# Layer-0 attention phase: modulation items moved behind the last gate projection with re-timed y chunks, and the weight combination split between VectorE and GpSimdE

A Trainium2 kernel in Tile, reviewed for correctness before it was run.

## The reference

~~~python
import math
import jax, jax.numpy as jnp
from jax import lax
import numpy as np
D_MODEL = 1024
BATCH = 1
SEQ = 256
DEPTH = 2
DEC_BATCH = 1
DEC_SEQ = 1024
PAST_LEN = 256
GRID_W = 64
N_MIXERS = 2
MIX_WIDTH = D_MODEL
DA_HEADS = 8
DA_DH = 64
DA_DV = 2 * DA_DH
DA_IN = 2 * DA_HEADS * 2 * DA_DH + DA_HEADS * DA_DV + MIX_WIDTH
MLA_HEADS = 8
MLA_Q_LORA = 384
MLA_KV_LORA = 256
MLA_NOPE = 128
MLA_ROPE = 64
MLA_DV = 128
MLA_IN = MLA_Q_LORA + MLA_KV_LORA + MLA_ROPE + MIX_WIDTH
ROPE_THETA = 10000.0
NORM_EPS = 1e-6
Q_BLOCK = 128
kernel_name = 'diffmla_prefix_diffusion_step'
F32 = jnp.float32
def rmsnorm(x, g):
    xf = x.astype(F32)
    y = xf * lax.rsqrt(jnp.mean(xf * xf, axis=-1, keepdims=True) + NORM_EPS)
    return (y * g.astype(F32)).astype(x.dtype)
def axial_rope(n_tokens, dim):
    rows = n_tokens // GRID_W
    row = jnp.repeat(jnp.arange(rows), GRID_W).astype(F32)
    col = jnp.tile(jnp.arange(GRID_W), rows).astype(F32)
    n_freq = dim // 4
    inv = ROPE_THETA ** (-jnp.arange(n_freq, dtype=F32) / n_freq)
    ang = jnp.concatenate([row[:, None] * inv, col[:, None] * inv], axis=-1)
    return jnp.cos(ang), jnp.sin(ang)
def apply_rope(x, cos, sin):
    shape = (cos.shape[0],) + (1,) * (x.ndim - 3) + (cos.shape[-1],)
    cos = cos.reshape(shape)
    sin = sin.reshape(shape)
    xf = x.astype(F32)
    half = x.shape[-1] // 2
    x1, x2 = xf[..., :half], xf[..., half:]
    out = jnp.concatenate([x1 * cos - x2 * sin, x1 * sin + x2 * cos], axis=-1)
    return out.astype(x.dtype)
def ada_mod(cond, w, b):
    m = jax.nn.silu(cond) @ w + b
    if m.ndim == 2:
        m = m[:, None, :]
    shift, scale, gate = jnp.split(m, 3, axis=-1)
    return shift, scale, gate
def map_query_blocks(fn, q):
    b, s = q.shape[0], q.shape[1]
    if s % Q_BLOCK != 0 or s <= Q_BLOCK:
        return fn(q)
    nb = s // Q_BLOCK
    qb = jnp.swapaxes(q.reshape((b, nb, Q_BLOCK) + q.shape[2:]), 0, 1)
    out = jnp.swapaxes(lax.map(fn, qb), 0, 1)
    return out.reshape((b, s) + out.shape[3:])
def diff_project(h, w_in):
    b, s = h.shape[:2]
    proj = h @ w_in
    nq = DA_HEADS * 2 * DA_DH
    q, k, v, gate = jnp.split(proj, [nq, 2 * nq, 2 * nq + DA_HEADS * DA_DV], axis=-1)
    q = q.reshape(b, s, DA_HEADS, 2, DA_DH)
    k = k.reshape(b, s, DA_HEADS, 2, DA_DH)
    v = v.reshape(b, s, DA_HEADS, DA_DV)
    return q, k, v, gate
def diff_attend(q, k, v, gate, lam, lam_init, g_sub):
    scale = DA_DH ** -0.5
    def block(qb):
        s = jnp.einsum('bqhcd,bkhcd->bhcqk', qb, k, preferred_element_type=F32) * scale
        p = jax.nn.softmax(s, axis=-1)
        w = p[:, :, 0] - lam * p[:, :, 1]
        return jnp.einsum('bhqk,bkhe->bqhe', w.astype(v.dtype), v)
    o = map_query_blocks(block, q)
    o = rmsnorm(o, g_sub) * (1.0 - lam_init)
    b, sq = o.shape[:2]
    return o.reshape(b, sq, MIX_WIDTH) * jax.nn.silu(gate)
def mla_project(h, w_in, g_qa, w_qb, g_kva):
    b, s = h.shape[:2]
    proj = h @ w_in
    q_a, kv_a, k_pe, gate = jnp.split(
        proj, [MLA_Q_LORA, MLA_Q_LORA + MLA_KV_LORA, MLA_Q_LORA + MLA_KV_LORA + MLA_ROPE], axis=-1)
    q = (rmsnorm(q_a, g_qa) @ w_qb).reshape(b, s, MLA_HEADS, MLA_NOPE + MLA_ROPE)
    c_kv = rmsnorm(kv_a, g_kva)
    return q, c_kv, k_pe, gate
def mla_rope(q, k_pe, cos, sin):
    q_pe = apply_rope(q[..., MLA_NOPE:], cos, sin)
    q = jnp.concatenate([q[..., :MLA_NOPE], q_pe], axis=-1)
    return q, apply_rope(k_pe, cos, sin)
def mla_attend(q, c_kv, k_pe, gate, w_kvb):
    b, sk = c_kv.shape[:2]
    kv = (c_kv @ w_kvb).reshape(b, sk, MLA_HEADS, MLA_NOPE + MLA_DV)
    k_nope, v = kv[..., :MLA_NOPE], kv[..., MLA_NOPE:]
    k = jnp.concatenate(
        [k_nope, jnp.broadcast_to(k_pe[:, :, None, :], (b, sk, MLA_HEADS, MLA_ROPE))], axis=-1)
    scale = (MLA_NOPE + MLA_ROPE) ** -0.5
    def block(qb):
        s = jnp.einsum('bqhd,bkhd->bhqk', qb, k, preferred_element_type=F32) * scale
        p = jax.nn.softmax(s, axis=-1)
        return jnp.einsum('bhqk,bkhe->bqhe', p.astype(v.dtype), v)
    o = map_query_blocks(block, q)
    sq = o.shape[1]
    return o.reshape(b, sq, MIX_WIDTH) * jax.nn.silu(gate)
def setup_inputs(seed: int = 0) -> dict:
    key = jax.random.key(seed)
    ks = iter(jax.random.split(key, 32))
    n_diff = (DEPTH + 1) // 2
    n_mla = DEPTH // 2
    def nrm(shape, scale=1.0):
        return jax.random.normal(next(ks), shape, F32) * scale
    def gain(shape):
        return 1.0 + nrm(shape, 0.05)
    return {
        'x_prompt': nrm((BATCH, SEQ, D_MODEL)),
        'x_sample': nrm((DEC_BATCH, DEC_SEQ, D_MODEL)),
        'cache_diff_k': nrm((DEC_BATCH, n_diff, PAST_LEN, DA_HEADS, 2, DA_DH)),
        'cache_diff_v': nrm((DEC_BATCH, n_diff, PAST_LEN, DA_HEADS, DA_DV)),
        'cache_mla_ckv': nrm((DEC_BATCH, n_mla, PAST_LEN, MLA_KV_LORA)),
        'cache_mla_kpe': nrm((DEC_BATCH, n_mla, PAST_LEN, MLA_ROPE)),
        'c': nrm((DEC_BATCH, D_MODEL)),
        'c_ctx': nrm((D_MODEL,)),
        'w_ada': nrm((DEPTH, D_MODEL, 3 * D_MODEL), 0.5 * D_MODEL ** -0.5),
        'b_ada': nrm((DEPTH, 3 * D_MODEL), 0.01),
        'g_pre': gain((DEPTH, D_MODEL)),
        'g_post': gain((DEPTH, D_MODEL)),
        'w_out': nrm((DEPTH, MIX_WIDTH, D_MODEL), MIX_WIDTH ** -0.5),
        'da_w_in': nrm((n_diff, D_MODEL, DA_IN), D_MODEL ** -0.5),
        'da_lam_q1': nrm((n_diff, DA_DH), 0.1),
        'da_lam_k1': nrm((n_diff, DA_DH), 0.1),
        'da_lam_q2': nrm((n_diff, DA_DH), 0.1),
        'da_lam_k2': nrm((n_diff, DA_DH), 0.1),
        'da_g_sub': gain((n_diff, DA_DV)),
        'mla_w_in': nrm((n_mla, D_MODEL, MLA_IN), D_MODEL ** -0.5),
        'mla_g_qa': gain((n_mla, MLA_Q_LORA)),
        'mla_w_qb': nrm((n_mla, MLA_Q_LORA, MLA_HEADS * (MLA_NOPE + MLA_ROPE)), MLA_Q_LORA ** -0.5),
        'mla_g_kva': gain((n_mla, MLA_KV_LORA)),
        'mla_w_kvb': nrm((n_mla, MLA_KV_LORA, MLA_HEADS * (MLA_NOPE + MLA_DV)), MLA_KV_LORA ** -0.5),
    }
def reference(x_prompt, x_sample, cache_diff_k, cache_diff_v, cache_mla_ckv, cache_mla_kpe,
              c, c_ctx, w_ada, b_ada, g_pre, g_post, w_out,
              da_w_in, da_lam_q1, da_lam_k1, da_lam_q2, da_lam_k2, da_g_sub,
              mla_w_in, mla_g_qa, mla_w_qb, mla_g_kva, mla_w_kvb):
    x_ctx = x_prompt
    x_lat = x_sample
    s_lat = x_lat.shape[1]
    rope_da = axial_rope(s_lat, DA_DH)
    rope_mla = axial_rope(s_lat, MLA_ROPE)
    st_dk, st_dv, st_ckv, st_kpe = [], [], [], []
    for i in range(DEPTH):
        j = i // N_MIXERS
        kind = i % N_MIXERS
        sh_c, sc_c, gt_c = ada_mod(c_ctx, w_ada[i], b_ada[i])
        sh_l, sc_l, gt_l = ada_mod(c, w_ada[i], b_ada[i])
        hc = rmsnorm(x_ctx, g_pre[i]) * (1.0 + sc_c) + sh_c
        hl = rmsnorm(x_lat, g_pre[i]) * (1.0 + sc_l) + sh_l
        if kind == 0:
            lam_init = 0.8 - 0.6 * math.exp(-0.3 * i)
            lam = (jnp.exp(jnp.sum(da_lam_q1[j].astype(F32) * da_lam_k1[j].astype(F32)))
                   - jnp.exp(jnp.sum(da_lam_q2[j].astype(F32) * da_lam_k2[j].astype(F32)))
                   + lam_init)
            qc, kc, vc, gc = diff_project(hc, da_w_in[j])
            st_dk.append(kc)
            st_dv.append(vc)
            oc = diff_attend(qc, kc, vc, gc, lam, lam_init, da_g_sub[j])
            ql, kl, vl, gl = diff_project(hl, da_w_in[j])
            ql = apply_rope(ql, *rope_da)
            kl = apply_rope(kl, *rope_da)
            kl = jnp.concatenate([kl, cache_diff_k[:, j]], axis=1)
            vl = jnp.concatenate([vl, cache_diff_v[:, j]], axis=1)
            ol = diff_attend(ql, kl, vl, gl, lam, lam_init, da_g_sub[j])
        else:
            qc, ckv_c, kpe_c, gc = mla_project(hc, mla_w_in[j], mla_g_qa[j], mla_w_qb[j], mla_g_kva[j])
            st_ckv.append(ckv_c)
            st_kpe.append(kpe_c)
            oc = mla_attend(qc, ckv_c, kpe_c, gc, mla_w_kvb[j])
            ql, ckv_l, kpe_l, gl = mla_project(hl, mla_w_in[j], mla_g_qa[j], mla_w_qb[j], mla_g_kva[j])
            ql, kpe_l = mla_rope(ql, kpe_l, *rope_mla)
            ckv_all = jnp.concatenate([ckv_l, cache_mla_ckv[:, j]], axis=1)
            kpe_all = jnp.concatenate([kpe_l, cache_mla_kpe[:, j]], axis=1)
            ol = mla_attend(ql, ckv_all, kpe_all, gl, mla_w_kvb[j])
        x_ctx = x_ctx + gt_c * rmsnorm(oc @ w_out[i], g_post[i])
        x_lat = x_lat + gt_l * rmsnorm(ol @ w_out[i], g_post[i])
    state_diff_k = jnp.stack(st_dk, axis=1)
    state_diff_v = jnp.stack(st_dv, axis=1)
    state_mla_ckv = jnp.stack(st_ckv, axis=1)
    state_mla_kpe = jnp.stack(st_kpe, axis=1)
    return (x_ctx, x_lat, state_diff_k, state_diff_v, state_mla_ckv, state_mla_kpe)
_drawn_inputs = setup_inputs
def setup_inputs(seed=0):
    import zlib
    import numpy as np
    out = dict(_drawn_inputs(seed))
    spreads = {}
    factors = {'cache_mla_kpe': 3.976,
     'b_ada': 2.78,
     'g_post': 2.84,
     'da_lam_q1': 200.0,
     'da_lam_k1': 2.86,
     'da_lam_q2': 2.905,
     'da_g_sub': 4.059,
     'mla_g_qa': 8.0}
    for name, (base, spread) in spreads.items():
        noise = np.random.default_rng([zlib.crc32(name.encode()), seed]).standard_normal(out[name].shape)
        drawn = base * np.exp(spread * noise) if base else spread * noise
        out[name] = __import__('jax').numpy.asarray(drawn.astype(out[name].dtype))
    for name, factor in factors.items():
        out[name] = (out[name] * factor).astype(out[name].dtype)
    return out
~~~

## The kernel before

This version passed the check below.

Parts that the change does not touch are left out, as marked.

~~~python
from contextlib import ExitStack
import concourse.bass as bass
import concourse.tile as tile
from concourse import mybir
from concourse.masks import make_identity
from concourse._compat import with_exitstack
F32 = mybir.dt.float32
F32R = mybir.dt.float32r
BF16 = mybir.dt.bfloat16
AF = mybir.ActivationFunctionType
ALU = mybir.AluOpType
AX = mybir.AxisListType
PSUM = bass.MemoryType.PSUM
DRAM = bass.MemoryType.DRAM
P = 128
D = 1024
KC = 8
H = 8
EPS = 1e-6
NPAIR = 5
CTXP = 4
class Ctx:
    pass
class Feeder:
    def __init__(self, gen):
        self.gen = gen
        self.done = 0.0
    def to(self, ns):
        while self.done < ns:
            v = next(self.gen, None)
            if v is None:
                return
            self.done += v
class Later:
    def __init__(self, every):
        self.every = every
        self.n = 0
        self.queue = []
    def add(self, gen, delay, key=None):
        self.queue.append((self.n + delay, gen, key))
    def tick(self):
        self.n += 1
        if self.n % self.every == 0 and self.queue and self.queue[0][0] <= self.n:
            self.step()
    def step(self):
        if next(self.queue[0][1], self) is self:
            self.queue.pop(0)
            return False
        return True
    def finish(self, key):
        while any(k == key for _, _, k in self.queue):
            self.step()
def drain(gen):
    for _ in gen:
        pass
def f32(ap):
    return ap.bitcast(F32)
class K:
    P1 = "v0 k0 q0 k1 q1 k2 q2 k3 q3"
    P2 = "v1 a0 a1 v2 g0 a2 v3 a3 g1 a4 g2 a5 y3"
    DA, DB, DC = "kpqv", "kpqkkpp", "pvvv"
    QO, QE, KS, VS = (3, 3, 6, 7), (2, 4, 7, 11), (3, 5, 6, 6), (6, 7, 8, 9, 10, 10, 12)
    AS, PS = (2, 2, 3, 3, 4, 4, 5, 5, 5, 6, 7, 7), (0, 1, 2, 3, 4, 5, 7, 10, 12, 13, 15)
    HD, HE = 28, 3
    HL = (1, 2, 3, 5, 6, 7)
    AC = 480.0
    DP, DT = 1, 3
    ORDER = (0, 1, CTXP, 2, 3)
    FEV, FOD, FX = (0.4, 0.4, 0.6, 1.0, 2.0, 0.4), (0.1, 0.1, 0.2, 0.3, 0.3, 0.1), (0.0, 0.0, 1.0, 1.6, 0.5, 0.6)
    def __init__(self, tc, I, O):
        self.tc = tc
        self.LO = [tc.nc.gpsimd, tc.nc.vector]
        self.nc = tc.nc
        self.I = I
        self.O = O
        self.n = 0
    def t(self, pool, shape, tag, dt=F32, bufs=None):
        self.n += 1
        kw = {} if bufs is None else {"bufs": bufs}
        return pool.tile(list(shape), dt, tag=tag, name=f"{tag}_{self.n}", **kw)
    @staticmethod
    def x_pair(pr, lat, ctx):
        rows = lat[0, pr * 256:(pr + 1) * 256] if pr < CTXP else ctx[0]
        return rows.rearrange("(t p) n -> p t n", p=P)
    def constants(self, cp, tmp, ps):
        nc, I = self.nc, self.I
        rb = self.t(tmp, [96, P], "rb")
        vecs = [I["c"][0], I["c_ctx"], I["g_pre"][0], I["g_pre"][1], I["g_post"][0], I["g_post"][1]]
        for i, v in enumerate(vecs):
            nc.scalar.dma_start(rb[8 * i:8 * i + 8, :], v.rearrange("(a p) -> a p", p=P))
        nc.scalar.dma_start(rb[48:96, :], I["b_ada"].rearrange("l (a p) -> (l a) p", p=P))
        idt = self.t(tmp, [P, P], "idt")
        make_identity(nc, idt)
        self.identr = self.t(cp, [P, P], "identr", F32R)
        nc.vector.tensor_copy(self.identr, idt)
        self.ident = f32(self.identr)
        self.mhalf = self.t(cp, [P, 2], "mhalf")
        nc.gpsimd.memset(self.mhalf, -0.5)
        pt = self.t(ps, [P, 512], "pj")
        nc.tensor.transpose(pt[:, 0:96], rb, self.ident[:96, :96])
        self.cols = self.t(cp, [P, 12, 8], "cols")
        nc.vector.tensor_copy(self.cols, pt[:, 0:96].rearrange("p (a b) -> p a b", b=8))
        th = self.t(cp, [P, 2, 8], "th")
        nc.scalar.activation(th, self.cols[:, 0:2, :], AF.Tanh, scale=0.5)
        cc = self.t(cp, [P, 2, 8], "cc")
# ... lines 106 to 111 left out
    def lam_consts(self, cp, tmp, xp):
# ... lines 113 to 132 left out
        nc.vector.tensor_scalar(out=self.negl[:, 0:1], in0=cl, scalar1=-1.0, scalar2=0.0, op0=ALU.mult, op1=ALU.add)
        gs = self.t(tmp, [P, 1], "gsub")
        nc.scalar.dma_start(gs, I["da_g_sub"][0].unsqueeze(1))
        self.gsub = self.t(cp, [P, 1], "gsub4")
        nc.vector.tensor_scalar(out=self.gsub, in0=gs, scalar1=0.4, scalar2=0.0, op0=ALU.mult, op1=ALU.add)
    def ada_cond(self, pool):
        nc = self.nc
# ... lines 140 to 148 left out
    def ada_item(self, l, ch, pj, pool, mtag, mw=512):
        W = self.I["w_ada"][l].rearrange("(kc p) n -> p kc n", p=P)
        def gen(ws):
            pt = self.t(pj(), [P, 512], "pj")
            for k, w in enumerate(ws):
                for j in range(2):
                    self.nc.tensor.matmul(pt[0:4, :], self.cond4[:, k, :], w[j], start=(k + j == 0),
                                          stop=(k == KC - 1 and j == 1))
                yield self.AC
                if k == 4:
# ... lines 159 to 165 left out
            yield 300
        return lambda: self.weights(W, [(ch * 512, 512)], kb=1, lo_engs=[self.nc.vector, self.nc.vector, self.nc.gpsimd]), gen
    @staticmethod
    def chain(items):
        ws = items[0][0]()
        for i, (_, gen) in enumerate(items):
            nxt = None
            for v in gen(ws):
                if v is None:
                    if i + 1 < len(items):
                        nxt = items[i + 1][0]()
                else:
                    yield v
            ws = nxt
    def ada_columns(self, l, ch, ms, ps, pstag):
        nc = self.nc
        pc = self.t(ps, [P, 512], pstag)
        nr = ms[0].shape[0]
        for b in range(4):
            nb = 4 // len(ms)
            nc.tensor.transpose(pc[:, nr * b:nr * b + nr], ms[b // nb][:, b % nb * P:(b % nb + 1) * P],
                                self.ident[0:nr, 0:nr])
        sec, k0 = ch // 2, 4 * (ch % 2)
        o = self.ada[l][:, sec, k0:k0 + 4, :]
        br = lambda v: v.unsqueeze(2).to_broadcast([P, 4, 2])
        pv = pc[:, 0:4 * nr].rearrange("p (k c) -> p k c", c=nr)
        nc.vector.tensor_tensor(out=o, in0=pv[:, :, 0:2], in1=br(self.bias1[:, 3 * l + sec, k0:k0 + 4]), op=ALU.add)
# ... lines 193 to 197 left out
    def rstd(self, pool, ss, n, width=1, tag="rs"):
        nc = self.nc
        v = self.t(pool, [P, width], tag + "v")
        nc.gpsimd.tensor_scalar(out=v, in0=ss, scalar1=1.0 / n, scalar2=EPS, op0=ALU.mult, op1=ALU.add)
        r = self.t(pool, [P, width], tag)
        nc.gpsimd.tensor_tensor(out=r, in0=v, in1=self.mhalf[:, 0:width], op=ALU.pow)
        return r
    def norm_pair(self, xs, pool, sp):
        nc = self.nc
        n = len(xs[0])
        ss = self.t(sp, [P, n, 2], "ss")
        for i, pieces in enumerate(xs):
# ... lines 210 to 212 left out
        if n == 2:
            nc.gpsimd.tensor_tensor(out=ss[:, 0, :], in0=ss[:, 0, :], in1=ss[:, 1, :], op=ALU.add)
        r = self.rstd(sp, ss[:, 0, :], D, 2)
        for i, pieces in enumerate(xs):
            for x in pieces:
                nc.vector.tensor_scalar(out=x, in0=x, scalar1=r[:, i:i + 1], scalar2=None, op0=ALU.mult)
    def big_pair(self, groups, pr):
        g = pr // 2
        if g not in groups:
            groups[g] = [self.t(self.big, [P, KC, 512 if g < 2 else 256], f"h{x}{g}", F32R, bufs=1) for x in "hl"]
        o = pr % 2 * 256
        return [v[:, :, o:o + 256] for v in groups[g]]
    def norm_pair_to_hT(self, xs, l, pair, big, pool, ps, pstag):
        nc = self.nc
        hh, hl = self.hT[pair] = self.big_pair(self.hG, pair)
        cond = 1 if pair == CTXP else 0
        for kk in range(0, KC, 2):
            pt = self.t(ps, [P, 2, 256], pstag)
            for j in range(2):
                for i, pieces in enumerate(xs):
                    x, o = (pieces[0], 0) if len(pieces) == 1 or kk < 6 else (pieces[1], 6)
                    nc.tensor.transpose(pt[:, j, i * P:(i + 1) * P], x[:, (kk + j - o) * P:(kk + j - o + 1) * P],
                                        self.ident)
            for j in range(2):
# ... lines 237 to 241 left out
                nc.vector.tensor_copy(hh[:, k, :], full)
                (nc.vector if k in (self.HL if l else (1, 3, 5, 7)) else nc.gpsimd).tensor_tensor(out=hl[:, k, :], in0=full, in1=f32(hh[:, k, :]),
                                                              op=ALU.subtract)
            yield kk
    def weights(self, W, cols, kb=2, lo_engs=None):
        nc, wp = self.nc, self.wp
        nk = W.shape[1]
        tot = sum(w for _, w in cols)
        out = []
        for k0 in range(0, nk, kb):
# ... lines 252 to 259 left out
            nc.scalar.copy(wh, st)
            (lo_engs or [nc.gpsimd])[k0 // kb % len(lo_engs or [0])].tensor_tensor(out=wl, in0=st, in1=f32(wh), op=ALU.subtract)
            out += [(wh[:, j, :], wl[:, j, :]) for j in range(kn)]
        return out
# ... lines 264 to 298 left out
    def l0_qk_item(self, kind, hp):
        nc, I, c = self.nc, self.I, self.c
        W = I["da_w_in"][0].rearrange("(kc p) n -> p kc n", p=P)
# ... lines 302 to 310 left out
        def turn(raw, t0):
# ... lines 312 to 315 left out
            for x in range(2):
                put(pt[:, x].rearrange("p t k -> p (t k)"), x, t0, 256, nc.scalar.copy)
        def gen(ws):
            if kind == "k":
                cr = self.t(c.stg, [P, 2, 256], "s")
                nc.sync.dma_start(cr, I["cache_diff_k"][0, 0, :, 2 * hp:2 * hp + 2].rearrange(
                    "(t p) h c d -> p t (h c d)", p=P))
                halves = self.t(c.stg, [P, 2, 256], "s")
                for t in range(2):
                    nc.gpsimd.tensor_copy(halves[:, t, :].rearrange("p (x g d) -> p x g d", g=4, x=2),
                                          cr[:, t, :].rearrange("p (g x d) -> p x g d", g=4, x=2))
            for tg in range(2):
                hh, hl = self.hG[tg]
                r = []
                for x in range(2):
                    ps = self.t(c.pj, [P, 512], "pj")
                    for k in range(KC):
                        self.mm3(ps, (ws[k][0][:, x, :], ws[k][1][:, x, :]), (hh[:, k, :], hl[:, k, :]),
                                 k == 0, k == KC - 1)
                        if k < KC - 1:
# ... lines 336 to 358 left out
            for i in range(2):
                for k in range(KC):
                    if kind == "k":
                        sl = slice(i * P, (i + 1) * P)
                        self.mm3(ps[:, i, :].rearrange("p (x d) -> p x d", x=2), (hh[:, k, sl], hl[:, k, sl]), ws[k],
                                 k == 0, k == KC - 1)
                    else:
                        self.mm3(ps[:, i, :], (ws[k][0][:, i, :], ws[k][1][:, i, :]), (hh[:, k, :], hl[:, k, :]),
                                 k == 0, k == KC - 1)
                    if k < KC - 1 or i == 0:
                        yield 360
            if kind == "k":
                mixed, raw = (self.t(c.stg, [P, 2, 256], "s") for _ in range(2))
                nc.scalar.copy(mixed, ps)
                for t in range(2):
                    nc.gpsimd.tensor_copy(raw[:, t, :].rearrange("p (g x d) -> p x g d", g=4, x=2),
                                          mixed[:, t, :].rearrange("p (x g d) -> p x g d", g=4, x=2))
                nc.sync.dma_start(self.O["dk"][0, 0, :, 2 * hp:2 * hp + 2].rearrange("(t p) h c d -> p t (h c d)", p=P),
                                  raw)
                self.rest.append(lambda: turn(mixed, 1280))
                yield 800
            else:
                for x in range(2):
                    put(ps[:, x, :], x, 1024, 256, nc.scalar.copy)
                yield 360
        return lambda: self.weights_x(W, (0 if kind == "q" else 1024) + hp * 256), gen
    def l0_tok_item(self, kind, hp, each=None):
        nc, I, c = self.nc, self.I, self.c
        W = I["da_w_in"][0].rearrange("(kc p) n -> p kc n", p=P)
        stage = lambda dt=F32: self.t(c.stg, [P, 2, 256], "s", dt)
        def put(src, slot):
            hi, lo = stage(F32R), stage(F32R)
            nc.scalar.copy(hi, src)
            nc.vector.tensor_tensor(out=lo, in0=src, in1=f32(hi), op=ALU.subtract)
            for o, v in zip(self.vd[hp], (hi, lo)):
                nc.sync.dma_start(o[:, slot:slot + 2, :], f32(v))
        def gen(ws):
            for pr in range(NPAIR):
                if kind == "v" and pr == 1:
                    cr = stage()
                    nc.sync.dma_start(cr, I["cache_diff_v"][0, 0, :, 2 * hp:2 * hp + 2].rearrange(
                        "(t p) h d -> p t (h d)", p=P))
                    put(cr, 8)
                ps = self.t(c.pj, [P, 2, 256], "pj")
                hh, hl = self.hT[pr]
                for i in range(2):
                    for k in range(KC):
                        self.mm3(ps[:, i, :], (hh[:, k, i * P:(i + 1) * P], hl[:, k, i * P:(i + 1) * P]), ws[k],
                                 k == 0, k == KC - 1)
                        if k < KC - 1 or i == 0:
# ... lines 409 to 411 left out
                if kind == "v":
                    put(ps, 2 * pr if pr < CTXP else 10)
                    if pr == CTXP:
                        raw = stage()
                        nc.scalar.copy(raw, ps)
                        nc.sync.dma_start(self.O["dv"][0, 0, :, 2 * hp:2 * hp + 2].rearrange(
                            "(t p) h d -> p t (h d)", p=P), raw)
                else:
                    g = stage()
                    nc.scalar.activation(g, ps, AF.Tanh, scale=0.5)
                    nc.vector.scalar_tensor_tensor(out=g, in0=g, scalar=1.0, in1=ps, op0=ALU.add, op1=ALU.mult)
                    nc.sync.dma_start(self.gdram[pr].rearrange("(t p) n -> p t n", p=P)[:, :, hp * 256:(hp + 1) * 256],
                                      g)
                if each:
                    each(pr)
                yield 360
                if pr == 3:
                    yield None
        return lambda: self.weights(W, [((2048 if kind == "v" else 3072) + hp * 256, 256)]), gen
    def l0_load_k(self, h):
        nc, c = self.nc, self.c
# ... lines 433 to 455 left out
    def l0_scores(self, u, q, ks):
        nc, c = self.nc, self.c
        kl = ks
        if u.pr == CTXP:
            S = self.t(c.sp, [P, 4, 256], "S")
# ... lines 461 to 486 left out
        u.zA = self.t(c.st, [P, 2], "zA")
        st = lambda cc, o: q[:, cc, o, u.i * P:(u.i + 1) * P]
        A = []
        for cc in range(2):
            S = self.t(c.sp, [P, 1024], "S")
            for so in (0, 512):
                for o in range(2):
                    nc.tensor.matmul(S[:, so:so + 512], st(cc, o), kl[cc][:, so:so + 512], start=(o == 0),
                                     stop=(o == 1))
            nc.vector.reduce_max(out=mA[:, cc:cc + 1], in_=S, axis=AX.X)
            A.append(S)
            yield
        mid = self.t(c.pj, [P, 2, 256], "pj")
        for cc in range(2):
            for o in range(2):
                nc.tensor.matmul(mid[:, cc, :], st(cc, o), kl[cc][:, 1024:1280], start=(o == 0), stop=(o == 1))
        nc.vector.reduce_max(out=m, in_=mid, axis=AX.X)
        nc.vector.tensor_tensor(out=m, in0=m, in1=mA, op=ALU.max)
        nc.vector.scalar_tensor_tensor(out=bias, in0=m, scalar=-0.125, in1=self.negl, op0=ALU.mult, op1=ALU.add)
        u.es = [self.t(c.ep, [P, 1280], "e") for _ in range(2)]
        for cc in range(2):
            nc.scalar.activation(u.es[cc][:, 0:1024], A[cc], AF.Exp, bias=bias[:, cc:cc + 1], scale=0.125,
                                 accum_out=u.zA[:, cc:cc + 1])
            nc.scalar.activation(u.es[cc][:, 1024:1280], mid[:, cc, :], AF.Exp, bias=bias[:, cc:cc + 1],
                                 scale=0.125, accum_out=u.Z[:, cc:cc + 1])
        yield
    def l0_weigh(self, u):
        nc, c = self.nc, self.c
        Z = u.Z
        if u.pr == CTXP:
            rz = self.t(c.st, [P, 4], "rzx", bufs=2)
            nc.vector.reciprocal(rz, Z)
            cf = self.t(c.st, [P, 2], "cfx")
            nc.vector.scalar_tensor_tensor(out=cf, in0=Z[:, 0:4:2], scalar=self.neglam, in1=rz[:, 1:4:2],
                                           op0=ALU.mult, op1=ALU.mult)
            for i in range(2):
                w = u.es[:, (2 * i + 1) * 256:(2 * i + 2) * 256]
                nc.vector.scalar_tensor_tensor(out=w, in0=w, scalar=cf[:, i:i + 1],
                                               in1=u.es[:, 2 * i * 256:(2 * i + 1) * 256], op0=ALU.mult, op1=ALU.add)
            u.rz = [rz[:, 0:1], rz[:, 2:3]]
            return
        nc.vector.tensor_tensor(out=Z, in0=Z, in1=u.zA, op=ALU.add)
        rz = self.t(c.st, [P, 2], "rz", bufs=6)
        nc.vector.reciprocal(rz, Z)
        cf = self.t(c.st, [P, 1], "cf")
        nc.vector.scalar_tensor_tensor(out=cf, in0=Z[:, 0:1], scalar=self.neglam, in1=rz[:, 1:2],
                                       op0=ALU.mult, op1=ALU.mult)
        e0, w = u.es
        for c0, cn in u.groups:
            sl = slice(c0 * P, (c0 + cn) * P)
            nc.vector.scalar_tensor_tensor(out=w[:, sl], in0=w[:, sl], scalar=cf, in1=e0[:, sl],
                                           op0=ALU.mult, op1=ALU.add)
        u.rz = [rz[:, 0:1]]
        u.e = w
    def l0_turn_ctx(self, u):
        nc, c = self.nc, self.c
        u.pth, u.ptl = ([self.t(c.pt, [P, 2, 256], f"pt{x}2", F32R)] for x in "hl")
        tp = self.t(c.tp, [P, 2, 256], "pj")
        for i in range(2):
            for j in range(2):
                o = (2 * i + 1) * 256 + j * P
                nc.tensor.transpose(tp[:, j, i * P:(i + 1) * P], u.es[:, o:o + P], self.ident)
        nc.scalar.copy(u.pth[0], tp)
        nc.vector.tensor_tensor(out=u.ptl[0], in0=tp, in1=f32(u.pth[0]), op=ALU.subtract)
    def p_transpose(self, u):
        nc, c = self.nc, self.c
        for g, (c0, cn) in enumerate(u.groups):
            tp = self.t(c.tp, [P, 4, P], c.ttag)
            for j in range(cn):
                nc.tensor.transpose(tp[:, j, :], u.e[:, (c0 + j) * P:(c0 + j + 1) * P], self.ident)
            hi = u.pth[g][:, 0:cn, u.i * P:(u.i + 1) * P]
            nc.scalar.copy(hi, tp[:, 0:cn, :])
            nc.vector.tensor_tensor(out=u.ptl[g][:, 0:cn, u.i * P:(u.i + 1) * P], in0=tp[:, 0:cn, :], in1=f32(hi),
                                    op=ALU.subtract)
            yield
    def l0_values(self, u, rz, vh, vl, feed):
        nc, c = self.nc, self.c
        h, pr = u.h, u.pr
        lat = pr < CTXP
        nch = 10 if lat else 2
        pv = self.t(c.tp, [P, 512], "pj")
        for ch in range(nch):
            g, j = ch // 4, ch % 4
            vs = ch if lat else 10 + ch
            self.mm3(pv[:, 0:256], (vh[:, vs, :], vl[:, vs, :]), (u.pth[g][:, j, :], u.ptl[g][:, j, :]),
                     ch == 0, ch == nch - 1)
        oT = self.t(c.st, [P, 256], "oT", bufs=1)
        nc.scalar.copy(oT, pv[:, 0:256])
        feed()
        for i in range(2):
            nc.tensor.transpose(pv[:, 256 + i * P:256 + (i + 1) * P], oT[:, i * P:(i + 1) * P], self.ident)
        y = self.t(c.st, [P, 2, P], "y", bufs=1)
        ss = self.t(c.st, [P, 2], "oss")
        nc.scalar.copy(y, pv[:, 256:512].rearrange("p (t d) -> p t d", t=2))
        yield
        for i in range(2):
            nc.scalar.activation(oT[:, i * P:(i + 1) * P], y[:, i, :], AF.Square,
                                 scale=rz[i], accum_out=ss[:, i:i + 1])
        r = self.rstd(c.st, ss, P, 2, tag="ors")
        for i in range(2):
            f = self.t(c.st, [P, 1], "of")
            nc.gpsimd.tensor_tensor(out=f, in0=r[:, i:i + 1], in1=rz[i], op=ALU.mult)
            nc.gpsimd.tensor_scalar(out=y[:, i, :], in0=y[:, i, :], scalar1=f, scalar2=None, op0=ALU.mult)
        nc.sync.dma_start(self.ydram[pr].rearrange("(t p) n -> p t n", p=P)[:, :, h * P:(h + 1) * P], y)
    def units(self):
        units = []
        for h in range(H):
            for pr in range(NPAIR):
                nch = 10 if pr < CTXP else 2
                groups = [(g, min(4, nch - g)) for g in range(0, nch, 4)]
                for i in range(2):
                    u = Ctx()
                    u.h, u.pr, u.i, u.groups = h, pr, i, groups
                    units.append(u)
        return units
    def l0_units(self):
        units = []
        for h in range(H):
            for pr in self.ORDER:
                for i in range(2 if pr < CTXP else 1):
                    u = Ctx()
                    u.h, u.pr, u.i, u.groups = h, pr, i, [(0, 4), (4, 4), (8, 2)]
                    u.first = len(units) % 9 == 0
                    units.append(u)
        return units
    def pt_tiles(self, u, prev):
        c = self.c
        if u.i == 0:
            u.pth = [self.t(c.pt, [P, 4 if i < 2 else 2, 256], f"pth{i}", F32R) for i in range(len(u.groups))]
            u.ptl = [self.t(c.pt, [P, 4 if i < 2 else 2, 256], f"ptl{i}", F32R) for i in range(len(u.groups))]
        else:
            u.pth, u.ptl = prev.pth, prev.ptl
    def y_chunk(self, pr, kk, late=None):
        nc, c = self.nc, self.c
        if late:
            y, g = (self.t(late, [P, 2, 256], "xt", bufs=3) for j in range(2))
        else:
            yg = self.t(c.kst, [P, 2, 2, 256], "kl", bufs=4)
            y, g = yg[:, 0], yg[:, 1]
        for o, src in ((y, self.ydram), (g, self.gdram)):
            nc.sync.dma_start(o, src[pr].rearrange("(t p) n -> p t n", p=P)[:, :, kk * 256:(kk + 1) * 256])
        nc.gpsimd.tensor_tensor(out=y, in0=y, in1=g, op=ALU.mult)
        yield 1
        if pr not in self.yT:
            self.yT[pr] = self.big_pair(self.yG, pr)
        hh, hl = self.yT[pr]
        pt = self.t(c.pj, [P, 2, 256], "pj")
        for j in range(2):
            for i in range(2):
                nc.tensor.transpose(pt[:, j, i * P:(i + 1) * P], y[:, i, j * P:(j + 1) * P], self.ident)
        nc.scalar.activation(hh[:, 2 * kk:2 * kk + 2, :], pt, AF.Copy, scale=self.gsub)
        nc.vector.scalar_tensor_tensor(out=hl[:, 2 * kk:2 * kk + 2, :], in0=pt, scalar=self.gsub,
                                       in1=f32(hh[:, 2 * kk:2 * kk + 2, :]), op0=ALU.mult, op1=ALU.subtract)
        yield 440
    def gate_y_item(self, hp):
        self.gated = -1
        def each(pr):
            self.gated = pr
        load, gate = self.l0_tok_item("g", hp, each)
        def gen(ws):
            gs = [self.y_chunk(pr, kk) for pr in range(NPAIR) for kk in range(3)]
            at = [34 + 4 * n for n in range(6)] + [64 + 2 * n for n in range(6)] + [99] * 5
            def step(n):
                if n < len(gs):
                    next(gs[n])
                return next(gs[n - 1]) if 1 <= n < len(gs) + 1 else 0
            n = cnt = 0
            for v in gate(ws):
                if v is not None:
                    cnt += 1
                    if cnt >= at[n]:
                        v += step(n)
                        n += 1
                yield v
            for n in range(n, len(gs) + 1):
                yield step(n)
        return load, gen
    def l0_heads(self, start):
        c = self.c
        self.yT, self.yG, self.rest = {}, {}, []
        mods = [(0, 4), (0, 5)] + [(1, j) for j in range(4)]
        def item(x):
            k, j = x[0], int(x[1])
            if k in "qk":
                return self.l0_qk_item(k, j), 32 * 693 + 16 * 360 + (880 if k == "k" else 0)
            if k == "a":
                return self.ada_item(*mods[j], lambda: c.pj, lambda: c.stg, "s"), KC * self.AC + 600
            if k == "y":
                return self.gate_y_item(j), 80 * 360 + 15 * 440
            return self.l0_tok_item(k, j), 80 * 360
        p1, p2 = ([item(x) for x in w.split()] for w in (self.P1, self.P2))
        T1, T2 = (sum(t for _, t in w) for w in (p1, p2))
        feeder = Feeder(self.chain([it for it, _ in p1 + p2]))
        PROJ = 80 * 360.0
        start(0, None)
        for pr in range(1, NPAIR):
            start(pr, lambda kk: feeder.to(PROJ / 5 * (pr - 1) + (kk + 2) * PROJ / 40 - 1))
        feeder.to(PROJ - 1)
        yield
        feeder.to(T1 - 1)
        units = self.l0_units()
        qs = {}
        ks, vs = {0: self.l0_load_k(0)}, {}
        def load_q(n):
            if n < len(units) and units[n].i == 0:
                u = units[n]
                qs[u.h, u.pr] = self.l0_load_q(u.h, u.pr)
        for n in range(3):
            load_q(n)
        vs[0] = self.l0_load_v(0)
        yield
        def scores(n):
            if n >= len(units):
                return iter(())
            u = units[n]
            return self.l0_scores(u, qs[u.h, u.pr], ks[u.h])
        base, acc, total = T1, [0.0], [T2]
        weight = 4 * sum(self.FEV) + 4 * sum(self.FOD) + sum(self.FX)
        def feed(w):
            acc[0] += w
            feeder.to(base + min(1.0, acc[0] / (8 * weight)) * total[0])
        feeder.to(base + 2000)
        drain(scores(0))
        feeder.to(base + 8000)
        drain(scores(1))
        self.l0_weigh(units[0])
        feeder.to(base + 12000)
        base, total[0] = base + 12000, T2 - 12000
        post, yc, ylist = iter(()), None, list(range(NPAIR))
        for n, u in enumerate(units):
            h, j = u.h, n % 9
            f = self.FX if u.pr == CTXP else self.FOD if u.i else self.FEV
            if j == 0 and h:
                vs[h] = self.l0_load_v(h)
            if j == 2 and h + 1 < H:
                ks[h + 1] = self.l0_load_k(h + 1)
            load_q(n + 3)
# ... lines 724 to 739 left out
            drain(sc)
            if n + 1 < len(units):
                self.l0_weigh(units[n + 1])
            drain(post)
            post = iter(())
            feed(f[3])
            if u.i or u.pr == CTXP:
                rz = u.rz * 1 if u.pr == CTXP else units[n - 1].rz + u.rz
                post = self.l0_values(u, rz, *vs[h], lambda: feed(f[4]))
                next(post)
            else:
                feed(f[4])
            if yc:
                drain(yc)
                yc = None
            if h == H - 1 and j >= 6 and ylist[0] < CTXP and self.gated >= min(CTXP, ylist[0] // 2 * 2 + 1):
                if ylist[0] < 2 or j == 8:
                    yc = self.y_chunk(ylist.pop(0), 3)
# ... lines 758 to 774 left out
    def out_items(self, l, yT, zp, pool, sp, pj, gps, after):
        nc = self.nc
        W = self.I["w_out"][l].rearrange("(kc p) n -> p kc n", p=P)
        zs, sss = {}, {}
        def item(n):
            def gen(ws):
                for pr in range(NPAIR):
                    gp = gps.get(1 if pr == CTXP else 0)
# ... lines 783 to 786 left out
                    yh, yl = yT[pr]
                    for tiles in [(0,), (1,)] if l and n == 3 and pr == NPAIR - 1 else [(0, 1)]:
                        ps = self.t(pj, [P, 2, 256], "pj")
                        for i in tiles:
                            for k in range(KC):
                                self.mm3(ps[:, i, :], (yh[:, k, i * P:(i + 1) * P], yl[:, k, i * P:(i + 1) * P]),
                                         ws[k], k == 0, k == KC - 1)
                                yield 1
                        for i in tiles:
                            nc.scalar.activation(self.t(pool, [P, D], "junk", BF16)[:, 0:256], ps[:, i, :], AF.Square,
                                                 accum_out=ss[:, n, i:i + 1])
                        zn = zs[pr][:, :, n * 256:(n + 1) * 256] if n < 3 else None
                        if n < 3 and gp is None:
                            nc.scalar.copy(zn, ps)
                        elif n < 3:
# ... lines 802 to 804 left out
                        if n == 2:
                            for j in (1, 2):
                                nc.gpsimd.tensor_tensor(out=ss[:, 0, :], in0=ss[:, 0, :], in1=ss[:, j, :], op=ALU.add)
                            nc.gpsimd.tensor_scalar(out=ss[:, 0, :], in0=ss[:, 0, :], scalar1=1.0 / D,
                                                    scalar2=EPS, op0=ALU.mult, op1=ALU.add)
                        after(n, pr, tiles, (zs[pr], ps, ss, gp))
                    if pr == 3:
                        yield None
            return lambda: self.weights(W, [(n * 256, 256)], lo_engs=self.LO), gen
        return [item(n) for n in range(4)]
    def residual(self, zz, tiles, x0, xt, gp, pool, sp):
        nc = self.nc
# ... lines 817 to 821 left out
        r = self.t(sp, [P, 2], "rs")[:, 0:hi - lo]
        nc.gpsimd.tensor_tensor(out=r, in0=v, in1=self.mhalf[:, 0:hi - lo], op=ALU.pow)
        for i in tiles:
            ri = r[:, i - lo:i - lo + 1]
            tmp = self.t(pool, [P, 256], "ztmp")
            nc.vector.scalar_tensor_tensor(out=tmp, in0=ps[:, i, :], scalar=ri, in1=gp[:, 768:1024],
                                           op0=ALU.mult, op1=ALU.mult)
            nc.gpsimd.tensor_tensor(out=xt[:, i, :], in0=xt[:, i, :], in1=tmp, op=ALU.add)
            if scaled is None:
                nc.vector.scalar_tensor_tensor(out=z[:, i, :], in0=z[:, i, :], scalar=ri, in1=gp[:, 0:768],
                                               op0=ALU.mult, op1=ALU.mult)
                nc.gpsimd.tensor_tensor(out=z[:, i, :], in0=z[:, i, :], in1=x0[i], op=ALU.add)
            else:
                nc.vector.scalar_tensor_tensor(out=z[:, i, :], in0=z[:, i, :], scalar=ri, in1=x0[i],
                                               op0=ALU.mult, op1=ALU.add)
    def l1_tok_item(self, cols, pj, evac, before):
        W = self.I["mla_w_in"][0].rearrange("(kc p) n -> p kc n", p=P)
        tot = sum(w for _, w in cols)
        def gen(ws):
            for pr in range(NPAIR):
                before(pr)
                ps = self.t(pj, [P, 2, 256], "pj")
                hh, hl = self.hT[pr]
                for i in range(2):
                    for k in range(KC):
                        self.mm3(ps[:, i, 0:tot], (hh[:, k, i * P:(i + 1) * P], hl[:, k, i * P:(i + 1) * P]), ws[k],
                                 k == 0, k == KC - 1)
                        yield 1
                evac(pr, ps)
                if pr == 3:
                    yield None
        return lambda: self.weights(W, cols, lo_engs=self.LO), gen
    def split_T(self, ps, pstag, srcs, out, nb):
        nc = self.nc
# ... lines 856 to 872 left out
    def l1_items(self, c1, c2, later, switch):
# ... lines 874 to 932 left out
        W = I["mla_w_in"][0].rearrange("(kc p) n -> p kc n", p=P)
        def gate_item(h):
            def gen(ws):
                yield None
                for s in range(0, NPAIR, 2):
# ... lines 938 to 1055 left out
    def l1_scores(self, u, kn, qn, qpe):
# ... lines 1057 to 1068 left out
        Z = self.t(c.st, [P, 2], "Z")
# ... lines 1070 to 1076 left out
        if lat:
            S = self.t(c.sp, [P, 1024], "S")
# ... lines 1079 to 1120 left out
    def l1_heads(self):
# ... lines 1122 to 1137 left out
        fills = {n: [] for n in range(len(units) + 2)}
        def at(h, j, *items):
            fills[10 * h + j] += items
        at(0, 0, ("p", 0), ("v", 0), ("q", 0), ("v", 0))
# ... lines 1142 to 1197 left out
    def run(self, ctx):
        tc, nc = self.tc, self.nc
        c = self.c = Ctx()
        pool = lambda st, name, bufs=1, **kw: st.enter_context(
            tc.tile_pool(name=name, bufs=bufs, reuse_waits="tile", **kw))
        cp = pool(ctx, "const")
        dp = ctx.enter_context(tc.tile_pool(name="dram", bufs=1, space=DRAM))
# ... lines 1205 to 1217 left out
        with ExitStack() as s1:
# ... lines 1219 to 1226 left out
            W = self.I["w_ada"][0].rearrange("(kc p) n -> p kc n", p=P)
# ... lines 1228 to 1400 left out
_INS = ['x_prompt', 'x_sample', 'cache_diff_k', 'cache_diff_v', 'cache_mla_ckv', 'cache_mla_kpe',
# ... lines 1402 to 1404 left out
_OUTS = [('xc', (1, 256, 1024)), ('xl', (1, 1024, 1024)), ('dk', (1, 1, 256, 8, 2, 64)), ('dv', (1, 1, 256, 8, 128)),
# ... lines 1406 to 1420 left out
def host_tables():
# ... lines 1422 to 1424 left out
    return {"rope": tab, "ropeT": np.ascontiguousarray(np.tile(tr, (1, 4, 1)).transpose(1, 0, 2))}
def kernel(**inputs):
# ... lines 1427 to 1434 left out
    for name, a in arrays.items():
        ins[name] = nc.dram_tensor(f"in_{name}_dram", a.shape, mybir.dt.from_np(a.dtype), kind="ExternalInput").ap()
    for i, (n, shape) in enumerate(_OUTS):
        outs[n] = nc.dram_tensor(f"out_{i}_dram", shape, F32, kind="ExternalOutput").ap()
# ... lines 1439 to 1443 left out
~~~

## The change

The change rebalances the background work fed into the layer-0 head loop. The V and gate projections now run first. The six modulation items follow the last gate item, and the 15 early y chunks are spread among them instead of inside the gate projection. The differential combination of the two softmax halves is split so that VectorE takes columns 0 to 767 and GpSimdE takes 768 to 1279, and late y chunks do their gate product on VectorE.

~~~diff
--- before.py
+++ after.py
@@ -56,9 +56,10 @@
 def f32(ap):
     return ap.bitcast(F32)
 class K:
     P1 = "v0 k0 q0 k1 q1 k2 q2 k3 q3"
-    P2 = "v1 a0 a1 v2 g0 a2 v3 a3 g1 a4 g2 a5 y3"
+    P2 = "v1 v2 g0 v3 g1 g2 y3"
+    YA = (0, 1, 2, 3, 4, 5)
     DA, DB, DC = "kpqv", "kpqkkpp", "pvvv"
     QO, QE, KS, VS = (3, 3, 6, 7), (2, 4, 7, 11), (3, 5, 6, 6), (6, 7, 8, 9, 10, 10, 12)
     AS, PS = (2, 2, 3, 3, 4, 4, 5, 5, 5, 6, 7, 7), (0, 1, 2, 3, 4, 5, 7, 10, 12, 13, 15)
     HD, HE = 28, 3
@@ -531,12 +532,13 @@
         cf = self.t(c.st, [P, 1], "cf")
         nc.vector.scalar_tensor_tensor(out=cf, in0=Z[:, 0:1], scalar=self.neglam, in1=rz[:, 1:2],
                                        op0=ALU.mult, op1=ALU.mult)
         e0, w = u.es
-        for c0, cn in u.groups:
-            sl = slice(c0 * P, (c0 + cn) * P)
-            nc.vector.scalar_tensor_tensor(out=w[:, sl], in0=w[:, sl], scalar=cf, in1=e0[:, sl],
-                                           op0=ALU.mult, op1=ALU.add)
+        sl = slice(0, 768)
+        nc.vector.scalar_tensor_tensor(out=w[:, sl], in0=w[:, sl], scalar=cf, in1=e0[:, sl], op0=ALU.mult, op1=ALU.add)
+        sl = slice(768, 1280)
+        nc.gpsimd.tensor_scalar(out=w[:, sl], in0=w[:, sl], scalar1=cf, scalar2=None, op0=ALU.mult)
+        nc.gpsimd.tensor_tensor(out=w[:, sl], in0=w[:, sl], in1=e0[:, sl], op=ALU.add)
         u.rz = [rz[:, 0:1]]
         u.e = w
     def l0_turn_ctx(self, u):
         nc, c = self.nc, self.c
@@ -624,9 +626,9 @@
             yg = self.t(c.kst, [P, 2, 2, 256], "kl", bufs=4)
             y, g = yg[:, 0], yg[:, 1]
         for o, src in ((y, self.ydram), (g, self.gdram)):
             nc.sync.dma_start(o, src[pr].rearrange("(t p) n -> p t n", p=P)[:, :, kk * 256:(kk + 1) * 256])
-        nc.gpsimd.tensor_tensor(out=y, in0=y, in1=g, op=ALU.mult)
+        (nc.vector if late else nc.gpsimd).tensor_tensor(out=y, in0=y, in1=g, op=ALU.mult)
         yield 1
         if pr not in self.yT:
             self.yT[pr] = self.big_pair(self.yG, pr)
         hh, hl = self.yT[pr]
@@ -637,27 +639,26 @@
         nc.scalar.activation(hh[:, 2 * kk:2 * kk + 2, :], pt, AF.Copy, scale=self.gsub)
         nc.vector.scalar_tensor_tensor(out=hl[:, 2 * kk:2 * kk + 2, :], in0=pt, scalar=self.gsub,
                                        in1=f32(hh[:, 2 * kk:2 * kk + 2, :]), op0=ALU.mult, op1=ALU.subtract)
         yield 440
-    def gate_y_item(self, hp):
+    def gate_y_item(self, hp, more):
         self.gated = -1
         def each(pr):
             self.gated = pr
         load, gate = self.l0_tok_item("g", hp, each)
         def gen(ws):
             gs = [self.y_chunk(pr, kk) for pr in range(NPAIR) for kk in range(3)]
-            at = [34 + 4 * n for n in range(6)] + [64 + 2 * n for n in range(6)] + [99] * 5
+            at = [90 + 3 * n for n in range(16)]
             def step(n):
                 if n < len(gs):
                     next(gs[n])
                 return next(gs[n - 1]) if 1 <= n < len(gs) + 1 else 0
             n = cnt = 0
-            for v in gate(ws):
-                if v is not None:
-                    cnt += 1
-                    if cnt >= at[n]:
-                        v += step(n)
-                        n += 1
+            for v in self.chain([(lambda: ws, gate)] + more):
+                cnt += 1
+                if n <= len(gs) and cnt >= at[n]:
+                    v += step(n)
+                    n += 1
                 yield v
             for n in range(n, len(gs) + 1):
                 yield step(n)
         return load, gen
@@ -671,9 +672,10 @@
                 return self.l0_qk_item(k, j), 32 * 693 + 16 * 360 + (880 if k == "k" else 0)
             if k == "a":
                 return self.ada_item(*mods[j], lambda: c.pj, lambda: c.stg, "s"), KC * self.AC + 600
             if k == "y":
-                return self.gate_y_item(j), 80 * 360 + 15 * 440
+                more = [item(f"a{n}") for n in self.YA]
+                return self.gate_y_item(j, [it for it, _ in more]), 80 * 360 + 15 * 440 + sum(t for _, t in more)
             return self.l0_tok_item(k, j), 80 * 360
         p1, p2 = ([item(x) for x in w.split()] for w in (self.P1, self.P2))
         T1, T2 = (sum(t for _, t in w) for w in (p1, p2))
         feeder = Feeder(self.chain([it for it, _ in p1 + p2]))
~~~

## The check

The check is the build for the chip, then a run in the instruction-level simulator with its race detector on. The run must end, and the outputs must be finite and agree with the reference within bounds. The ways it can end:

A. it passes
B. a data race: two accesses to the same memory (SBUF, PSUM or DRAM) that nothing orders, a PSUM bank conflict among them
C. a semaphore race: a wait that different increments can meet, or an increment or clear that is not ordered with a wait and can change what the wait sees
D. deadlock or hang: instructions wait on each other for ever, whether the build finds the cycle, the simulator stops, or the run times out
E. NaN or inf turns up in an output or on the way
F. wrong values: finite, but they differ from the reference by more than the check allows
G. a read of memory that was never written or still holds another tile's data, or an access out of bounds
H. the build refuses the kernel: no space, an operand or instruction that the hardware rules do not allow, or a check of the builder such as low-precision accumulation
I. the chip stops the program with an error

## The review, before the run

**ydram reads against writes (highest risk).** A y chunk traced before its heads are written would read unwritten DRAM.
- `y_chunk(pr, kk)` for kk 0..2 reads heads 0..5 of `ydram` and the g0..g2 columns of `gdram`.
- Time units: V and gate items take 28800 each, and a modulation item takes 8·480+600 = 4440. T2 = 172800 + 26640 + 35400 = 234840, unchanged.
- y3 now starts at 172800 and its gate part ends at 201600 (count 80). Count 90 is traced at about 205740.
- Feed weight per head is 4·4.8 + 4·1.1 + 3.7 = 27.3, so eight heads total 218.4.
- Position 205740 maps to (205740−12000)/222840·218.4 ≈ 189.9. Head 6 runs from 163.8 to 191.1, so the first chunk is traced at the end of head 6. Head 5 finished long before.
- g0..g2 all precede y3, so `gdram` is written too.

**Step counts.** The gate item gives 16 yields per pair, 80 in all. Each modulation item appears to give ten: eight of `AC` and two of 300, which matches the `+ 600` estimate. That makes 140. `at` runs 90..135 for n = 0..15, so all 16 steps fall inside the loop. `n <= len(gs)` guards index 16, and the trailing loop covers any shortfall.

**Nested chain.** `self.chain([(lambda: ws, gate)] + more)` consumes the `None` marks. The gate's mark after pair 3 loads a0's weights, and each modulation item loads its successor. y3 is the last outer item, so nothing outside needs a `None`. The pairings V/gate→a and a0→a1 existed before, so weight slots meet no new kind of overlap.

**h slots reused by yT.** `big_pair` uses one buffer per group, so yG must follow the last read of hG. Every chunk now comes after all 80 gate yields, and the modulation items read `cond4`, not hT. This is safer than the old interleaving.

**"kl" slots (least trusted place).**
- There are four buffers. From `kl[cc]`, a head appears to hold two, although `l0_load_k` is not shown.
- The first `yg` is now traced near head 6, j = 7, instead of in head 7. Head 7's K was loaded at head 6, j = 2.
- The prologue drains scores 0 and 1 and weighs unit 0; the loop weighs n+1. Scores therefore run two units ahead, so head 6's final scores are traced at j = 6, before `yg`.
- `yg` waits for head 6's slots, whose readers and `mid` tiles precede its own PSUM tile in "pj" order. No cycle forms.
- The kk = 3 chunks can add a third live tile. Head 7's last scores are traced at j = 6, before the first of them, and no further K is loaded, so three chunk tiles fit in the four buffers.

**kk = 3 gating.** `self.gated` reaches 4 at 201600, about feed weight 186, which is earlier than before. The test at head 7, j ≥ 6, holds. Pair 2 at j = 8 still follows its drained values.

**PSUM.** An open modulation tile takes the place of the open gate tile while a chunk takes its own "pj" tile. The number of held tiles does not rise. Accumulation groups sit in separate tiles.

**Modulation consumers.** Chunks (0,4), (0,5) and (1,0..3) feed the output stage and layer 1. The estimates sum to the same T2. The last step is traced when `done` is about 300 below the target, so rounding in `acc` does not drop it.

**V availability.** v1, v2 and v3 finish at 28800, 57600 and 115200, no later than before, and ahead of heads 2, 4 and 6.

**Weight split.**
- 0..768 and 768..1280 cover all 1280 columns that `p_transpose` reads.
- The GpSimdE operands `w`, `e0` and `cf` are in SBUF. The Trainium skill's PSUM page bars GpSimdE only from PSUM.
- The multiply then the in-place add are Tile-tracked on the same bytes. The two engines write disjoint columns, and group 1's transposes depend on both.
- fp32 rounding differs at most in the last bits.

**Late product.** `(nc.vector if late else nc.gpsimd)` takes SBUF fp32 tiles, which is legal on both engines.

Chances: A 0.88, B 0.01, C 0.005, D 0.05, E 0.01, F 0.02, G 0.015, H 0.005, I 0.005.

Forecast: A

## The result

The version passed the check. It also gave the right result on a Trainium2 chip.

## An earlier try

An earlier version of this change was refused by the build:

~~~text
ValueError: I-3238: Engine Pool is invalid for TensorScalarPtr instruction. Must be DVE. A scalar_tensor_tensor runs only on the Vector engine (DVE), and the compiler refuses the program. Use nc.vector.scalar_tensor_tensor
  line 1288, in run: drain(heads)
  line 54, in drain: for _ in gen:
  line 711, in l0_heads: self.l0_weigh(units[0])
  line 537, in l0_weigh: eng.scalar_tensor_tensor(out=w[:, sl], in0=w[:, sl], scalar=cf, in1=e0[:, sl], op0=ALU.mult, op1=ALU.add)
~~~

From that version to this one:

~~~diff
--- before.py
+++ after.py
@@ -51,20 +51,20 @@
         while any(k == key for _, _, k in self.queue):
             self.step()
 def drain(gen):
     for _ in gen:
         pass
 def f32(ap):
     return ap.bitcast(F32)
 class K:
     P1 = "v0 k0 q0 k1 q1 k2 q2 k3 q3"
-    P2 = "v1 a0 a1 v2 g0 v3 g1 g2 y3"
-    YA = (2, 3, 4, 5)
+    P2 = "v1 v2 g0 v3 g1 g2 y3"
+    YA = (0, 1, 2, 3, 4, 5)
     DA, DB, DC = "kpqv", "kpqkkpp", "pvvv"
     QO, QE, KS, VS = (3, 3, 6, 7), (2, 4, 7, 11), (3, 5, 6, 6), (6, 7, 8, 9, 10, 10, 12)
     AS, PS = (2, 2, 3, 3, 4, 4, 5, 5, 5, 6, 7, 7), (0, 1, 2, 3, 4, 5, 7, 10, 12, 13, 15)
     HD, HE = 28, 3
     HL = (1, 2, 3, 5, 6, 7)
     AC = 480.0
     DP, DT = 1, 3
     ORDER = (0, 1, CTXP, 2, 3)
     FEV, FOD, FX = (0.4, 0.4, 0.6, 1.0, 2.0, 0.4), (0.1, 0.1, 0.2, 0.3, 0.3, 0.1), (0.0, 0.0, 1.0, 1.6, 0.5, 0.6)
@@ -527,20 +527,23 @@
             u.rz = [rz[:, 0:1], rz[:, 2:3]]
             return
         nc.vector.tensor_tensor(out=Z, in0=Z, in1=u.zA, op=ALU.add)
         rz = self.t(c.st, [P, 2], "rz", bufs=6)
         nc.vector.reciprocal(rz, Z)
         cf = self.t(c.st, [P, 1], "cf")
         nc.vector.scalar_tensor_tensor(out=cf, in0=Z[:, 0:1], scalar=self.neglam, in1=rz[:, 1:2],
                                        op0=ALU.mult, op1=ALU.mult)
         e0, w = u.es
-        for eng, sl in ((nc.vector, slice(0, 512)), (nc.gpsimd, slice(512, 1280))):
-            eng.scalar_tensor_tensor(out=w[:, sl], in0=w[:, sl], scalar=cf, in1=e0[:, sl], op0=ALU.mult, op1=ALU.add)
+        sl = slice(0, 768)
+        nc.vector.scalar_tensor_tensor(out=w[:, sl], in0=w[:, sl], scalar=cf, in1=e0[:, sl], op0=ALU.mult, op1=ALU.add)
+        sl = slice(768, 1280)
+        nc.gpsimd.tensor_scalar(out=w[:, sl], in0=w[:, sl], scalar1=cf, scalar2=None, op0=ALU.mult)
+        nc.gpsimd.tensor_tensor(out=w[:, sl], in0=w[:, sl], in1=e0[:, sl], op=ALU.add)
         u.rz = [rz[:, 0:1]]
         u.e = w
     def l0_turn_ctx(self, u):
         nc, c = self.nc, self.c
         u.pth, u.ptl = ([self.t(c.pt, [P, 2, 256], f"pt{x}2", F32R)] for x in "hl")
         tp = self.t(c.tp, [P, 2, 256], "pj")
         for i in range(2):
             for j in range(2):
                 o = (2 * i + 1) * 256 + j * P
@@ -638,19 +641,19 @@
                                        in1=f32(hh[:, 2 * kk:2 * kk + 2, :]), op0=ALU.mult, op1=ALU.subtract)
         yield 440
     def gate_y_item(self, hp, more):
         self.gated = -1
         def each(pr):
             self.gated = pr
         load, gate = self.l0_tok_item("g", hp, each)
         def gen(ws):
             gs = [self.y_chunk(pr, kk) for pr in range(NPAIR) for kk in range(3)]
-            at = [34 + 4 * n for n in range(6)] + [66 + 3 * n for n in range(6)] + [84 + 4 * n for n in range(4)]
+            at = [90 + 3 * n for n in range(16)]
             def step(n):
                 if n < len(gs):
                     next(gs[n])
                 return next(gs[n - 1]) if 1 <= n < len(gs) + 1 else 0
             n = cnt = 0
             for v in self.chain([(lambda: ws, gate)] + more):
                 cnt += 1
                 if n <= len(gs) and cnt >= at[n]:
                     v += step(n)
@@ -705,19 +708,19 @@
             acc[0] += w
             feeder.to(base + min(1.0, acc[0] / (8 * weight)) * total[0])
         feeder.to(base + 2000)
         drain(scores(0))
         feeder.to(base + 8000)
         drain(scores(1))
         self.l0_weigh(units[0])
         feeder.to(base + 12000)
         base, total[0] = base + 12000, T2 - 12000
-        post, yc, ylist = iter(()), None, [0, 1, CTXP, 2, 3]
+        post, yc, ylist = iter(()), None, list(range(NPAIR))
         for n, u in enumerate(units):
             h, j = u.h, n % 9
             f = self.FX if u.pr == CTXP else self.FOD if u.i else self.FEV
             if j == 0 and h:
                 vs[h] = self.l0_load_v(h)
             if j == 2 and h + 1 < H:
                 ks[h + 1] = self.l0_load_k(h + 1)
             load_q(n + 3)
             sc = scores(n + 2)
@@ -745,20 +748,20 @@
             if u.i or u.pr == CTXP:
                 rz = u.rz * 1 if u.pr == CTXP else units[n - 1].rz + u.rz
                 post = self.l0_values(u, rz, *vs[h], lambda: feed(f[4]))
                 next(post)
             else:
                 feed(f[4])
             if yc:
                 drain(yc)
                 yc = None
-            if h == H - 1 and j >= 4 and self.gated >= min(CTXP, ylist[0] // 2 * 2 + 1):
-                if j >= (4, 5, 8, 9, 7)[ylist[0]]:
+            if h == H - 1 and j >= 6 and ylist[0] < CTXP and self.gated >= min(CTXP, ylist[0] // 2 * 2 + 1):
+                if ylist[0] < 2 or j == 8:
                     yc = self.y_chunk(ylist.pop(0), 3)
                     next(yc)
             feed(f[5])
         feeder.to(base + total[0] + 1e6)
         drain(post)
         if yc:
             drain(yc)
         self.ylate = ylist
     def gp_rows(self, pool, l, cond, ps, pstag):
~~~

## Which parts matter

Each of these was run through the same check:

- the change without its part at lines 535 to 538 (from `for c0, cn in u.groups:`) of the kernel before: passed the check
- the change without its part at lines 628 to 628 (from `nc.gpsimd.tensor_tensor(out=y, in0=y, in1=g, op=ALU.mult)`) of the kernel before: passed the check

## Why

**Legality of the moved multiply-add.** This is the one place where a run shows how the change could have broken. The earlier try issued `eng.scalar_tensor_tensor(...)` with `nc.gpsimd` on columns 512 to 1279. The build refused it: "Engine Pool is invalid for TensorScalarPtr instruction. Must be DVE."

Its operands `w`, `cf` and `e0` were tiles of the same kinds as now. The instruction on that engine was the fault.

The version that passed splits the work into `nc.gpsimd.tensor_scalar(... scalar1=cf, scalar2=None, op0=ALU.mult)` and `nc.gpsimd.tensor_tensor(... op=ALU.add)`. The kernel before already used both forms on that engine. `l0_values` multiplies by a per-partition `f`, and `residual` adds with `nc.gpsimd.tensor_tensor`.

**Coverage and order of the combination.** `slice(0, 768)` and `slice(768, 1280)` meet exactly and cover the ten 128-column chunks.
- `cf` is written by VectorE before either half uses it, so the GpSimdE multiply has a tracked cross-engine dependency.
- The add reads the bytes that the multiply wrote. Tile tracks that pair too, and both instructions use the same partitions.
- Group 1 of `p_transpose` spans columns 512 to 1023, so it depends on both halves.

A gap between the slices would leave columns holding plain exponentials, which means wrong values (not run).

**When the y chunks are traced.** T2 stays at 234840. y3 starts at 172800 and its 80 gate yields end at 201600.
- Count 90 is reached at about 205740, if a modulation item yields ten times. On the feed scale that is 189.9, or 26.1 of 27.3 within head 6, in trip j = 7.
- Heads 0 to 5 and g0 to g2 are all traced by then, so the DRAM rows and columns for kk 0 to 2 are written.
- yG reuses the single slots of hG. All gate matmuls of layer 0 come earlier in code than the first `big_pair(self.yG, pr)`.

**The four "kl" slots.** The first `yg` tile is traced after `scores(n + 2)` has drained head 6's last unit, which happens in head 6, j = 6. If a head holds two tiles, `yg` waits for slots whose readers stand earlier in code.

A list starting at about 76 would put that tile around j = 5, ahead of those scores. The waiter would then precede its holder's readers, and the build could find a deadlock (not run).

**The step list.** `at` has 16 entries for 15 chunks plus one lagging step. `if n <= len(gs) and cnt >= at[n]` tests the bound first. Without that test, `at[16]` would raise an index error once all steps were done (not run). `chain` also swallows the `None` marks, so `v += step(n)` never meets one.

**What the runs settle.** The change without the weight split passed, and so did the change without the late product on VectorE. Neither part is needed for the other or for the new schedule to pass.

No run isolates the re-timing, because it is present in every run after the refusal. The refused try stopped at `self.l0_weigh(units[0])`, so its own step list and its `ylist` order were never tested. The "kl" and PSUM slot arguments also rest on `l0_load_k` and the end of `ada_item`, parts of which are left out above.

## On a chip

The result shown says that the version also gave the right result on a Trainium2 chip, so that question is closed for the run shown. The Trainium skill's SBUF page says that a VectorE instruction with two SBUF inputs and a GpSimdE instruction that reads SBUF exclude each other on the shared port pair. The two halves may therefore block one another there, which affects time and not values; no timing is shown.

## The review in hindsight

The forecast was right. The deciding step was placing the first chunk by number: "Position 205740 maps to (205740−12000)/222840·218.4 ≈ 189.9." That figure closed the `ydram` reads and the order against head 6's last scores. The item order closed the `gdram` reads, and the count closed the reuse of the hG slots, since the first chunk comes at 90, after all 80 gate yields.

There is one real flaw. The weight split was declared legal with "The GpSimdE operands `w`, `e0` and `cf` are in SBUF." That checks where the operands live, not whether the engine has the instruction.

The earlier try met the same memory condition and was still refused. The missing check was at hand in the code: `l0_values` already runs `nc.gpsimd.tensor_scalar` with a `[P, 1]` scalar, while every visible `scalar_tensor_tensor` in the kernel before is on `nc.vector`. The low chance for H came out right, but the argument given did not earn it.

The review named the "kl" slots as the least trusted place and said that `l0_load_k` was not shown, which was a fair limit.

## What to carry to other kernels

When work moves to another engine, check the instruction form on that engine as well as the memory of its operands. Here the build refused a fused `scalar_tensor_tensor` on GpSimdE and accepted the same arithmetic there as a `tensor_scalar` and a `tensor_tensor`. When background work is re-timed by counts, turn the first new position into a trip number, then compare it with the last write of what it reads and the last read of each slot it reuses. A refused build tests nothing past the line it stops at, so later parts of that version remain unknown.
